# A change to a kernel

A Trainium2 kernel in Tile. Each change is traced through the code before it is run; then its result is given, and at the end why.

## The inputs

From the reference program:

~~~python
D_MODEL = 1024
BATCH = 1
SEQ = 1024
DEPTH = 2
N_MEM = 256
D_MIX = D_MODEL
GROUP_WIDTH = D_MIX // 4
HEAD_DIM = 64
N_HEADS = GROUP_WIDTH // HEAD_DIM
RET_QK_DIM = HEAD_DIM // 2
RET_CHUNK = 128
RW_DECAY_LORA = 64
RW_A_LORA = 64
RW_GATE_LORA = 128
RW_DECAY_SCALE = math.exp(-0.5)
RW_GN_EPS = 64e-5
SSM_STATE = 128
SSM_GROUPS = 2
SSM_CONV = 4
SSM_CHUNK = 128
SSM_XBC = GROUP_WIDTH + 2 * SSM_GROUPS * SSM_STATE
DSA_KV_DIM = HEAD_DIM
IDX_HEADS = 4
IDX_DIM = 32
DSA_TOPK_MAX = 256
DSA_QBLOCK = 128
X_HEADS = 4
X_HEAD_DIM = D_MODEL // X_HEADS
D_FF = 2816
FFN_CONV = 3
ROPE_THETA = 10000.0
NORM_EPS = 1e-6
RET_SPLITS = (N_HEADS * RET_QK_DIM, N_HEADS * RET_QK_DIM, GROUP_WIDTH, GROUP_WIDTH)
RW_SPLITS = (GROUP_WIDTH, GROUP_WIDTH, GROUP_WIDTH, RW_DECAY_LORA, RW_A_LORA, RW_GATE_LORA)
SSM_SPLITS = (GROUP_WIDTH, SSM_XBC, N_HEADS)
DSA_SPLITS = (GROUP_WIDTH, DSA_KV_DIM, DSA_KV_DIM, IDX_HEADS * IDX_DIM, IDX_DIM, IDX_HEADS)
N_IN = sum(GROUP_COLS)
~~~

The reference program's inputs, by name, type and shape:

~~~text
x: float32 [1, 1024, 1024]
mem: float32 [1, 256, 1024]
norm_mix: float32 [2, 1024]
w_in: float32 [2, 1024, 3368]
rwkv_mu: float32 [2, 1024]
rwkv_w0: float32 [2, 256]
rwkv_w2: float32 [2, 64, 256]
rwkv_a0: float32 [2, 256]
rwkv_a2: float32 [2, 64, 256]
rwkv_g2: float32 [2, 128, 256]
rwkv_k_k: float32 [2, 256]
rwkv_k_a: float32 [2, 256]
rwkv_r_k: float32 [2, 4, 64]
rwkv_ln_w: float32 [2, 256]
rwkv_ln_b: float32 [2, 256]
ssm_conv_w: float32 [2, 4, 768]
ssm_conv_b: float32 [2, 768]
ssm_dt_bias: float32 [2, 4]
ssm_a_log: float32 [2, 4]
ssm_d: float32 [2, 4]
ssm_norm: float32 [2, 256]
idx_k_norm: float32 [2, 32]
w_out: float32 [2, 1024, 1024]
norm_cross: float32 [2, 1024]
norm_mem: float32 [2, 1024]
wq_x: float32 [2, 1024, 1024]
wk_x: float32 [2, 1024, 1024]
wv_x: float32 [2, 1024, 1024]
wo_x: float32 [2, 1024, 1024]
norm_ffn: float32 [2, 1024]
w_up: float32 [2, 1024, 5632]
ffn_conv_w: float32 [2, 3, 2816]
ffn_conv_b: float32 [2, 2816]
w_down: float32 [2, 2816, 1024]
norm_final: float32 [1024]
~~~

## The kernel

This version passes the check below. Parts that the changes do not touch are left out, as marked.

~~~python
import math
from contextlib import ExitStack, nullcontext
from itertools import chain, islice
import numpy as np
import concourse.bass as bass
import concourse.tile as tile
from concourse import mybir
F32 = mybir.dt.float32
F32R = mybir.dt.float32r
BF16 = mybir.dt.bfloat16
I32 = mybir.dt.int32
AF = mybir.ActivationFunctionType
OP = mybir.AluOpType
AX = mybir.AxisListType
PSUM = bass.MemoryType.PSUM
DRAM = bass.MemoryType.DRAM
D = 1024
T = 1024
TH = 512
L = 2
NMEM = 256
FF = 2816
KC = D // 128
NF = FF // 128
EPS = 1e-6
RW_C = math.exp(-0.5)
NTOK = 328
TOPK = 256
MP = 8 * 16 * 129
GROUPS = [4, 4, 4, 5, 5]
MO_ORDER = [2, 3, 6, 7, 4, 5, 0, 1]
MO_SPLIT = 5
URGENT = 3000
PRE, AHEAD = 7, 2
RATE = 100, 100
# ... lines 36 to 62 left out
J = {"rw": 0, "ds": 8, "rt": 12, "ss": 16}
VEC = {}
def _vec_layout():
    at = 0
    for name, n in [("nmix", 8), ("ncross", 8), ("nffn", 8), ("nmem", 8), ("mu", 8), ("w0", 2),
                    ("a0", 2), ("kk", 2), ("ka", 2), ("rk", 2), ("lnw", 2), ("lnb", 2), ("cw", 24),
                    ("cb", 6), ("d", 2), ("sn", 2), ("ikg", 1), ("ikgs", 1), ("fcw", 66),
                    ("fcb", 22), ("dtb", 4), ("alog", 4), ("fin", 8)]:
        VEC[name] = at
        at += n
    return at
NV = _vec_layout()
# ... lines 75 to 77 left out
    def angle(half):
        inv = np.float32(10000.0) ** (-np.arange(half, dtype=np.float32) / np.float32(half))
        return (pos[:, None] * inv.astype(np.float32)[None, :]).astype(np.float32).astype(np.float64)
# ... lines 81 to 121 left out
def prep(inp):
# ... lines 123 to 125 left out
    def slabs(w, cols):
        o = np.empty((L, len(cols), 128, KC, len(cols[0])), np.float32)
        for l in range(L):
            for j, cc in enumerate(cols):
                o[l, j] = w[l][:, cc].reshape(KC, 128, len(cc)).transpose(1, 0, 2)
        return o.reshape(L, len(cols), 128, -1)
# ... lines 132 to 151 left out
    def put(name, a, tiles_):
        vec[:, :, VEC[name]:VEC[name] + tiles_] = a.reshape(L, tiles_, 128).transpose(0, 2, 1)
# ... lines 154 to 170 left out
    put("ikg", np.tile(ikg, (1, 4)), 1)
    put("ikgs", np.tile(np.concatenate([ikg[:, 16:], ikg[:, :16]], 1), (1, 4)), 1)
# ... lines 173 to 182 left out
TILES = [(e, c, *(slice(64 * i, 64 * i + 64) for i in (e, c, c ^ e))) for e in range(2) for c in range(2)]
class Slab:
    def __init__(self, hi, lo):
        self.parts = hi, lo
    def __getitem__(self, ix):
        return self.parts[ix[1]][(ix[0],) + tuple(ix[2:])]
class K:
    def __init__(self, ctx, tc, a, out, dbg=None):
        self.tc, self.nc, self.a, self.out, self.dbg = tc, tc.nc, a, out, dbg
        pool = lambda name, bufs, **kw: ctx.enter_context(tc.tile_pool(name=name, bufs=bufs, **kw))
        self.cp = pool("cp", 1)
        self.lp = pool("lp", 1)
        self.hp = pool("hp", 8)
# ... lines 196 to 198 left out
        self.ws = pool("ws", 2)
        self.op = pool("op", 1)
        self.pa = pool("pa", 4, space=PSUM)
        self.pt = self.pa
        self.pr = pool("pr", 2, space=PSUM)
# ... lines 204 to 206 left out
        self.setup()
    def hilo(self, hi, lo, src, lo_eng=None):
        self.nc.scalar.copy(hi, src)
        self.lo(lo, src, hi, lo_eng)
    def lo(self, lo, src, hi, eng=None):
        (eng or self.nc.vector).tensor_tensor(out=lo, in0=src, in1=hi.bitcast(F32), op=OP.subtract)
    def mm(self, out, lhsT, rhs, start=True, stop=True):
        self.nc.tensor.matmul(out, lhsT=lhsT, rhs=rhs, start=start, stop=stop)
    def mm3(self, out, wh, wl, xh, xl, start=True, stop=True):
        self.mm(out, wh, xh, start, False)
        self.mm(out, wh, xl, False, False)
        self.mm(out, wl, xh, False, stop)
    def turn(self, out, x):
        self.nc.tensor.transpose(out, x, self.I)
    def slab(self, src, n=1024):
        with self.urgent():
            raw = self.wr.tile([128, 1024], F32, name="wraw", tag="wraw")
            with self.tc.issue_after(self.first.ins) if 0 < len(self.loads) < 4 else nullcontext():
                self.loads.append(self.nc.sync.dma_start(raw[:, :n], src))
            hi = self.ws.tile([128, 1024], F32R, name="whi", tag="whi")
            lo = self.ws.tile([128, 1024], F32R, name="wlo", tag="wlo")
            self.hilo(hi[:, :n], lo[:, :n], raw[:, :n])
        return Slab(hi, lo)
    def after(self, n):
        return self.tc.issue_after(self.loads[n].ins)
    def dram(self, name, shape, dt=F32):
        return self.dp.tile(list(shape), dt, name=name, tag=name)
    def bc(self, ap, n):
        return ap.to_broadcast([ap.shape[0], n])
    def rsq(self, pool, src, n, scale, eps, name, bufs=None):
        r = pool.tile([128, 16], F32, name=name, tag=name, **({"bufs": bufs} if bufs else {}))
        if isinstance(eps, float):
            self.nc.vector.tensor_scalar(r[:, :n], src, scale, eps, op0=OP.mult, op1=OP.add)
        else:
            self.nc.vector.scalar_tensor_tensor(r[:, :n].rearrange("p (a b) -> p a b", b=eps.shape[-1]),
                                                src.rearrange("p (a b) -> p a b", b=eps.shape[-1]), scale,
                                                eps, op0=OP.mult, op1=OP.add)
        self.nc.gpsimd.tensor_tensor(out=r[:, :n], in0=r[:, :n], in1=self.mhalf[:, :n], op=OP.pow)
        return r
    def setup(self):
        nc, a = self.nc, self.a
        self.vec = self.cp.tile([128, L, NV], F32, name="vec")
        nc.scalar.dma_start(self.vec, a["vec"].rearrange("l p n -> p l n"))
        self.x0 = []
        for k in range(KC):
            t = self.hp.tile([128, TH], F32, name="h", tag="h")
# ... lines 253 to 255 left out
        self.mhalf = self.cp.tile([128, 16], F32, name="mhalf")
        nc.vector.memset(self.mhalf, -0.5)
        early = self.op.tile([128, 16], F32, name="xsm", tag="xsm", bufs=2)
        nc.scalar.activation(early, self.mhalf, AF.Exp)
    def setup2(self):
        nc, a = self.nc, self.a
        self.cm = self.cp.tile([128, 7, 128], F32, name="cm")
        nc.sync.dma_start(self.cm, a["cm"])
        self.I = self.cm[:, 0, :]
# ... lines 265 to 268 left out
        self.Ur = self.cp.tile([128, 128], F32R, name="Ur")
        ur = self.op.tile([128, TH], F32, name="nt", tag="tmp", bufs=6)
        nc.sync.dma_start(ur[:, :128], a["ur"])
        nc.scalar.copy(self.Ur, ur[:, :128])
        hb = self.cp.tile([128, L, 4], F32, name="hb")
# ... lines 274 to 276 left out
        self.hka = self.cp.tile([128, L, 2], F32, name="hka")
        self.hkb = self.cp.tile([128, L, 2], F32, name="hkb")
        nc.vector.tensor_scalar(self.hka, self.V("ka", 2), 0.5, None, op0=OP.mult)
        nc.vector.tensor_scalar(self.hkb, self.V("ka", 2), -0.5, 1.0, op0=OP.mult, op1=OP.add)
        an = self.cp.tile([128, L, 4], F32, name="an")
# ... lines 282 to 284 left out
        self.I2 = self.cp.tile([128, 64], F32, name="I2")
        for o in (0, 64):
            nc.gpsimd.tensor_copy(self.I2[o:o + 64], self.cm[o:o + 64, 0, o:o + 64])
        self.causr = self.cp.tile([128, 128], F32R, name="causr")
        nc.scalar.copy(self.causr, self.causal)
    def V(self, name, n=1, l=None, j=0):
        at = VEC[name] + j
        if l is None:
            return self.vec[:, :, at:at + n]
        return self.vec[:, l, at:at + n]
    def sq_acc(self, acc, x, k, eng=None):
        nc = self.nc
        n = x.shape[-1]
        if k == 0:
            nc.scalar.activation(acc, x, AF.Square)
        else:
            s = self.op.tile([128, TH], F32, name="sq", tag="tmp", bufs=6)
            nc.scalar.activation(s[:, :n], x, AF.Square)
            (eng or (nc.vector if k == KC - 1 else nc.gpsimd)).tensor_tensor(out=acc, in0=acc, in1=s[:, :n], op=OP.add)
    def rstd(self, acc, n, nfeat, side=False):
        nt = n // 128
        ss = (self.px.tile([128, 512], F32, name="ss", tag="px") if side
              else self.pt.tile([128, 512], F32, name="ss", tag="acc"))
        for t in range(nt):
            self.mm(ss[:, t:t + 1], acc[:, t * 128:(t + 1) * 128], self.ones)
        return self.rsq(self.op, ss[:, :nt], nt, 1.0 / nfeat, EPS, "rsn", 3)
    def rstd_bc(self, r, n):
        bcp = self.pt.tile([128, 512], F32, name="rbc", tag="acc")
        for t in range(n // 128):
            self.turn(bcp[:, t * 128:(t + 1) * 128], self.bc(r[:, t:t + 1], 128))
        return bcp
    def gained(self, x, gname, l, k, dst=None):
        hl = dst if dst is not None else self.hn.tile([128, 2, TH], F32R, name="hn", tag="hn")
        g = self.V(gname, 1, l, k)
        self.nc.scalar.mul(hl[:, 0, :], x, g)
        self.nc.vector.scalar_tensor_tensor(hl[:, 1, :], x, g, hl[:, 0, :].bitcast(F32), op0=OP.mult, op1=OP.subtract)
        return hl
    def urgent(self):
        return self.tc.high_priority(offset=URGENT)
    def load_h(self, l, hf, own=None):
        src = self.a["xT"][:, hf * TH:(hf + 1) * TH] if l == 0 else self.spill[hf]
        hs = []
        for k in range(KC):
            t = (own or self.hp).tile([128, TH], F32, name="h", tag="h", bufs=KC)
            with nullcontext() if l or own else self.after(8):
                (self.nc.scalar if l else self.nc.sync).dma_start(t, src[k * 128:(k + 1) * 128, :])
            hs.append(t)
        return hs
    def proj(self, l, hf):
# ... lines 334 to 343 left out
        rb = self.op.tile([128, TH + 2], F32, name="rb", tag="gs", bufs=2)[:, :TH]
        late, behind = [], 1 if l or hf else 2
        def evac(ps, dst):
            e = self.op.tile([128, TH], F32, name="pev", tag="tmp", bufs=6)
            nc.vector.tensor_tensor(out=e, in0=ps, in1=rb, op=OP.mult)
            nc.scalar.dma_start(dst, e)
# ... lines 350 to 357 left out
        for item in order:
# ... lines 359 to 364 left out
            for j in js:
                w = self.slab(self.a["win"][l, J[name] + j])
                ps = self.pa.tile([128, TH], F32, name="pacc", tag="acc")
# ... lines 368 to 390 left out
    def proj_tok(self, l, hn, r, dst):
        pss = [(self.pa if t < 2 else self.pt).tile([128, 512], F32, name="ptok", tag="acc")
# ... lines 393 to 401 left out
        for t in range(4):
            e = self.op.tile([128, TH], F32, name="pev", tag="tmp", bufs=6)
            self.nc.scalar.mul(e[:, :NTOK], pss[t][:, :NTOK], r[:, t:t + 1])
            self.nc.scalar.dma_start(dst[t], e[:, :NTOK])
    def memkv_steps(self, l):
        nc = self.nc
        n = NMEM
        ms = [self.ap_.tile([128, 4, n], F32, name="act", tag="act") for _ in range(2)]
# ... lines 410 to 414 left out
        mn = [self.ap_.tile([128, 2, 2, n], F32R, name="act", tag="act") for _ in range(4)]
# ... lines 416 to 418 left out
        if l == 0:
            acc = self.op.tile([128, TH], F32, name="macc", tag="tmp", bufs=6)[:, :n]
            for k in range(KC):
                self.sq_acc(acc, ms[k], k)
            self.rmem = self.lp.tile([128, 16], F32, name="rmem")
            self.rbm = self.lp.tile([128, n], F32, name="rbm")
# ... lines 425 to 430 left out
        for h in range(4):
            for i in range(2):
                w = self.slab(self.a["wk"][l, 2 * h + i])
                ps = self.pa.tile([128, TH], F32, name="pacc", tag="acc")
# ... lines 435 to 437 left out
                e = self.op.tile([128, TH], F32, name="pev", tag="tmp", bufs=6)
# ... lines 439 to 441 left out
            pss = [self.pt.tile([128, TH], F32, name="pacc", tag="acc") for m in range(2)]
# ... lines 443 to 452 left out
            for m in range(2):
                e = self.op.tile([128, TH], F32, name="pev", tag="tmp", bufs=6)
                nc.scalar.mul(e[:, :256], pss[m][:, :256], self.rmem[:, m:m + 1])
                nc.scalar.dma_start(kv[h, :, 512 + m * 256:512 + (m + 1) * 256], e[:, :256])
            yield 2.6
    def add_h(self, hs, o, ps, acc=None, norm=None, cs=slice(0, TH)):
        h = hs[o][:, cs]
        with self.urgent():
            self.nc.vector.tensor_tensor(out=h, in0=ps, in1=h, op=OP.add)
            if acc is not None:
                if norm:
                    norm[0].append(self.gained(h, norm[1], norm[2], o))
                self.sq_acc(acc[:, cs], h, o)
    def dense(self, l, w, xs, hs, acc, norm):
        for ks in (range(MO_SPLIT), range(MO_SPLIT, KC)):
            for o in range(8):
                s = self.slab(self.a[w][l, o, :, ks[0] * 128:(ks[-1] + 1) * 128], len(ks) * 128)
                ps = self.pa.tile([128, TH], F32, name="pacc", tag="acc")
                for i, k in enumerate(ks):
                    self.mm3(ps, s[:, 0, i * 128:(i + 1) * 128], s[:, 1, i * 128:(i + 1) * 128],
                             xs[k][:, 0, :], xs[k][:, 1, :], i == 0, k == ks[-1])
                self.add_h(hs, o, ps, acc if ks[0] else None, norm)
                yield 0.65 * len(ks)
    def newacc(self, own=None):
        return (own or self.op).tile([128, TH], F32, name="acc", tag="acc", bufs=2 if own else 1)
    def load_mo(self, l, hf, ks, own=None):
        for k in ks:
            i, j = MO_ORDER[k] // 2, MO_ORDER[k] % 2
            ts = []
            for n in (j, j + 2) if i == 3 else (j,):
                t = (own or self.op).tile([128, TH], F32, name="nt", tag="tmp", bufs=4 if own else 6)
                last = self.nc.scalar.dma_start(t, self.MO[l, hf][i][n])
                ts.append(t)
            hl = self.hn.tile([128, 2, TH], F32R, name="hn", tag="hn")
# ... lines 487 to 492 left out
    def outer(self, l, hf, own=None, after=()):
# ... lines 494 to 500 left out
        after = iter(after)
# ... lines 502 to 508 left out
    def cross(self, l, hn, acc, hs, gain):
        nc = self.nc
        rq = self.op.tile([128, 16], F32, name="rq", tag="rq", bufs=1)
        def scales():
            with self.urgent():
                r = self.rstd(acc, TH, D)
                nc.vector.tensor_scalar(rq[:, 0:4], r[:, 0:4], 1.0 / 16, None, op0=OP.mult)
                nc.vector.tensor_scalar(rq[:, 4:8], r[:, 0:4], -1.0 / 16, None, op0=OP.mult)
        def query(h, i):
            s = self.slab(self.a["wq"][l, 2 * h + i])
            ps = self.pa.tile([128, TH], F32, name="pacc", tag="acc")
            for k in range(KC):
                self.mm3(ps, s[:, 0, k * 128:(k + 1) * 128], s[:, 1, k * 128:(k + 1) * 128],
                         hn[k][:, 0, :], hn[k][:, 1, :], k == 0, k == KC - 1)
            q = self.ap_.tile([128, 2, TH], F32R, name="act", tag="act")
            with self.urgent():
                self.hilo(q[:, 0, :], q[:, 1, :], ps)
            return q
        def weights(h, qs):
            kv = self.slab(self.kv[l][h, :, 0:512], 512)
            P = [self.op.tile([128, TH], F32, name="xP", tag="tmp", bufs=6) for _ in range(2)]
            P = [P[t // 2][:, (t % 2) * 256:(t % 2) * 256 + 256] for t in range(4)]
            sm = self.op.tile([128, 16], F32, name="xsm", tag="xsm", bufs=2)
            for tp in range(2):
                lg = self.pt.tile([128, 2, 256], F32, name="lg", tag="acc")
# ... lines 534 to 551 left out
        def turned(h, P):
            PT = []
            for m in range(2):
                ps = self.pt.tile([128, TH], F32, name="ptp", tag="acc")
                for t in range(4):
                    nc.tensor.transpose(ps[:, t * 128:(t + 1) * 128], P[t][:, m * 128:(m + 1) * 128], self.I)
                pt = self.ap_.tile([128, 2, TH], F32R, name="act", tag="act")
                with self.urgent():
                    self.hilo(pt[:, 0, :], pt[:, 1, :], ps)
                PT.append(pt)
            return h, PT
        def attend(h, PT):
            xo = []
            kv = self.slab(self.kv[l][h, :, 512:1024], 512)
            for d in range(2):
                ps = self.pt.tile([128, TH], F32, name="po", tag="acc")
# ... lines 568 to 571 left out
                x = self.ap_.tile([128, 2, TH], F32R, name="act", tag="act")
# ... lines 573 to 576 left out
        def out(hp, xo, os):
            for o in os:
                s = self.slab(self.a["wo2"][l, hp, o])
                for o2 in range(2):
                    ps = self.pa.tile([128, TH], F32, name="pacc", tag="acc")
                    for k in range(4):
                        c = (o2 * 4 + k) * 128
                        self.mm3(ps, s[:, 0, c:c + 128], s[:, 1, c:c + 128], xo[k][:, 0, :], xo[k][:, 1, :],
                                 k == 0, k == 3)
                    self.add_h(hs, 2 * o + o2, ps, acc if hp else None, (hn2, gain, l))
                yield 5.2
# ... lines 588 to 628 left out
    def ffn(self, l, hf, hn, hs, acc, norm):
# ... lines 630 to 636 left out
        def up(f):
            nonlocal rb
            pss = []
            for i in range(2):
                s = self.slab(self.a["wup"][l, 2 * f + i])
                ps = self.pa.tile([128, TH], F32, name="pacc", tag="acc")
# ... lines 643 to 653 left out
            gs = self.op.tile([128, TH + 2], F32, name="gs", tag="gs", bufs=2)
# ... lines 655 to 661 left out
            c = self.op.tile([128, TH], F32, name="cv", tag="tmp", bufs=6)
# ... lines 663 to 668 left out
            th = self.op.tile([128, TH], F32, name="th", tag="tmp", bufs=6)
# ... lines 670 to 672 left out
            u = self.ap_.tile([128, 2, TH], F32R, name="act", tag="act")
# ... lines 674 to 677 left out
        for gi, g in enumerate(groups):
# ... lines 679 to 687 left out
            if last:
                acc = self.op.tile([128, TH + 2], F32, name="acc", tag="gs", bufs=2)[:, :TH]
            parts = [slice(0, TH // 2), slice(TH // 2, TH)] if last and self.own else [slice(0, TH)]
            fin = iter(())
            for cs in parts:
                w = cs.stop - cs.start
                for o in range(0, 8, 2):
                    pair = []
                    for o2 in range(2):
                        s = self.slab(self.a["wdn"][l, o + o2, :, g[0] * 128:(g[0] + n) * 128], n * 128)
                        ps = self.pa.tile([128, TH], F32, name="pacc", tag="acc")[:, :w]
# ... lines 699 to 713 left out
    def finish(self, hf, hs, acc, cs=slice(0, TH)):
        n = cs.stop - cs.start
        r = self.rstd(acc[:, cs], n, D)
        yield 1
        bcp = self.rstd_bc(r, n)[:, :n]
        for k in range(KC):
            t = self.op.tile([128, TH], F32, name="nt", tag="tmp", bufs=6)
            self.nc.vector.scalar_tensor_tensor(t[:, :n], hs[k][:, cs], self.V("fin", 1, 0, k), bcp, op0=OP.mult, op1=OP.mult)
            self.nc.scalar.dma_start(self.out[k * 128:(k + 1) * 128, hf * TH + cs.start:hf * TH + cs.stop], t[:, :n])
        yield 1
    def put_h(self, hf, hs):
        d = self.dram(f"hs{hf}", [D, TH])
        for k in range(KC):
            self.nc.scalar.dma_start(d[k * 128:(k + 1) * 128, :], hs[k])
        self.spill[hf] = d
    def left(self, l, hf):
        yield from self.need(l, hf, "rw0")
        if hf == 0:
            self.layer_consts(l)
            self.S[l] = self.lp.tile([128, 2, 64], F32, name="S", tag="S", bufs=3)
# ... lines 734 to 738 left out
        self.WC = self.lp.tile([128, 2, 8], F32, name="WC", tag="WC", bufs=2)
# ... lines 740 to 763 left out
    def RT(self, name, shape, dt=F32, bufs=None):
        return self.rw.tile([128] + shape, dt, name="r_" + name, tag="r_" + name, bufs=bufs)
    def rw_shift(self, dst, raw, l, hf, c0, tiles):
        nc = self.nc
        for i, j in enumerate(tiles):
            G = self.G[l, hf]["rw"][j]
# ... lines 770 to 782 left out
    def rw_gates(self, l, hf, qr):
        nc, R = self.nc, self.RT
        x2 = R("x2", [2, 256])
        self.rw_shift(x2, R("raw2", [2, 257]), l, hf, qr * 256, (6, 7))
        self.wl = R("wl", [256])
        nc.scalar.activation(self.wl[0:64], x2[0:64, 0, :], AF.Tanh)
        self.al = x2[64:128, 0, :]
        gl = x2[:, 1, :]
        nc.scalar.activation(gl, gl, AF.Tanh, scale=0.5)
        nc.vector.tensor_scalar(gl, gl, 0.5, 0.5, op0=OP.mult, op1=OP.add)
        self.gl = gl
    def rw_pre(self, l, hf, qr, p):
        nc, R = self.nc, self.RT
# ... lines 796 to 798 left out
        ps = lambda nm: self.pr.tile([128, 2, 256], F32, name=nm, tag="pr")
# ... lines 800 to 818 left out
        kk, sq = R("kk", [256]), R("sq", [256])
# ... lines 820 to 852 left out
        am = [self.pr.tile([128, 2, 64], F32, name="pab", tag="pr") for _ in range(2)]
# ... lines 854 to 864 left out
        nc, R, nd = self.nc, self.RT, self.nd
# ... lines 866 to 879 left out
    def mats(self, d, m, n, b):
        return bass.AP(tensor=d.tensor, offset=d.offset + m * MP + b * 64 * 129, ap=[[128, 64], [MP, n], [1, 64]])
    def rw_unit(self, l, u):
        nc, R = self.nc, self.RT
        tt, stt, copy = nc.vector.tensor_tensor, nc.vector.scalar_tensor_tensor, nc.scalar.copy
        ps = lambda nm: [self.pr.tile([128, 8, 64], F32, name=nm, tag="pr") for _ in range(2)]
        I2 = self.I2.rearrange("s (o c) -> s o c", o=1).to_broadcast([128, 2, 64])
        IN = R("IN", [2, 5, 128])
# ... lines 888 to 893 left out
        X = lambda p, e: self.X[:, 4 * p + 2 * (u % 2) + e, :]
        B = R("B", [2, 24, 64])
# ... lines 896 to 906 left out
        KA, KR, BR, AB = (lambda p, e, i=i: B[:, e, 2 * i + p, :] for i in range(4))
# ... lines 908 to 928 left out
        Z = R("Z", [2, 6, 64])
# ... lines 930 to 947 left out
        GG = R("G", [2, 4, 64], bufs=2)
# ... lines 949 to 956 left out
        Q, y = QY[:, 0:2], QY[:, 2:4]
        q = ps("q")
        BF = B.rearrange("s e i t -> s (e i) t")
# ... lines 960 to 980 left out
        S = self.S[l]
        sp, ys = ps("sp")
        for c in range(2):
# ... lines 984 to 990 left out
            S2 = self.lp.tile([128, 2, 64], F32, name="S", tag="S", bufs=3)
            for p in range(2):
                stt(S2[:, p], sp[:, 2 * c + p, :], wc(p, c), Ps[:, c, p], op0=OP.mult, op1=OP.add)
            S = S2
# ... lines 995 to 1000 left out
    def head_bc(self, x, r, n):
        self.nc.vector.tensor_copy(x.rearrange("p (a o) -> p a o", a=n),
                                   r[:, 0:n].rearrange("p (a o) -> p a o", o=1).to_broadcast([128, n, 64]))
        return x
    def rw_out(self, l, hf, qr, p):
        nc, R = self.nc, self.RT
        ts, tt, stt = nc.vector.tensor_scalar, nc.vector.tensor_tensor, nc.vector.scalar_tensor_tensor
        ps = lambda nm: self.pr.tile([128, 512], F32, name=nm, tag="pr")
# ... lines 1009 to 1015 left out
        sq = R("sq", [256])
# ... lines 1017 to 1030 left out
    def ssd(self, l, hf, xp, psum, ptag):
# ... lines 1032 to 1034 left out
        def R(name, shape, dt=F32, bufs=None):
            return xp.tile([128] + shape, dt, name="s_" + name, tag="s_" + name, bufs=bufs)
# ... lines 1037 to 1059 left out
        cdp = psum.tile([128, 512], F32, name="cdp", tag=ptag)
# ... lines 1061 to 1063 left out
        for qr in range(2):
            BC = R("BC", [2, 4, 256], F32R)
# ... lines 1066 to 1103 left out
            ss = psum.tile([128, 512], F32, name="sss", tag=ptag)
            for t in range(2):
                for p in range(2):
                    self.mm(ss[:, t:t + 1], sq[:, p, t * 128:(t + 1) * 128], self.ones, p == 0, p == 1)
            rs = self.rsq(xp, ss[:, 0:2], 2, 1.0 / 256, EPS, "s_rs")
            nb = psum.tile([128, 512], F32, name="snb", tag=ptag)
            for t in range(2):
                self.turn(nb[:, t * 128:(t + 1) * 128], self.bc(rs[:, t:t + 1], 128))
            for p in range(2):
                stt(sq[:, p, :], y[:, p, :], self.V("sn", 1, l, p), nb[:, 0:256], op0=OP.mult, op1=OP.mult)
            nc.sync.dma_start(self.MO[l, hf][2].rearrange("j p t -> p j t")[:, :, c0:c0 + 256], sq)
    def ssd_chunk(self, l, R, BC, xs, y, dt, lhl, cd, c, ci, psum, ptag):
        nc = self.nc
        tt, act = nc.vector.tensor_tensor, nc.scalar.activation
        sl = slice(ci * 128, ci * 128 + 128)
        px = lambda nm: psum.tile([128, 4, 128], F32, name=nm, tag=ptag)
        cau = self.causal
# ... lines 1121 to 1127 left out
        E = R("E", [4, 128])
# ... lines 1129 to 1150 left out
        vv = R("vv", [2, 4, 64], F32R)
        self.hilo(vv[:, 0], vv[:, 1], v)
        vd = R("vd", [2, 4, 64], F32R)
        tt(out=v, in0=v, in1=E[:, :, 127:128].to_broadcast([128, 4, 64]), op=OP.mult)
        self.hilo(vd[:, 0], vd[:, 1], v)
        cb = px("cb")
        for g in range(2):
# ... lines 1158 to 1164 left out
        sh = R("sh", [2, 4, 128], F32R).rearrange("p i (g e) t -> p i g e t", g=2)
        self.hilo(sh[:, 0], sh[:, 1], sc)
        yi = px("yi")
        for g in range(2):
            vs = lambda i: vv[:, i, 2 * g:2 * g + 2, :]
            self.mm3(yi[:, 2 * g:2 * g + 2, :], vs(0), vs(1), sh[:, 0, g], sh[:, 1, g])
        St = self.SS[l]
        if St is not None:
# ... lines 1173 to 1177 left out
        for e in range(2):
            o = slice(64 * e, 64 * e + 64)
            src = yi.rearrange("p (g e) t -> p g e t", g=2)[o, :, e, :]
            if St is not None:
# ... lines 1182 to 1187 left out
        S2 = self.lp.tile([128, 4, 64], F32, name="SSf", tag="SSf", bufs=2)
# ... lines 1189 to 1195 left out
        Sr = self.lp.tile([128, 2, 4, 64], F32R, name="SSr", tag="SSr", bufs=1)
        self.hilo(Sr[:, 0], Sr[:, 1], S2)
        self.SS[l] = (S2, Sr)
    def ret(self, l, hf, xp, quarters, psum, ptag):
# ... lines 1200 to 1203 left out
        def R(name, shape, dt=F32, tag=None):
            tag = tag or name
            return xp.tile([128] + shape, dt, name="e_" + tag, tag="e_" + tag)
        Gr, Gt = self.G[l, hf]["rt"], self.G[l, hf]["tk"]
        for c0 in (w * q for q in quarters):
            cs = slice(c0, c0 + w)
            tcs = slice(hf * TH + c0, hf * TH + c0 + w)
            tb = R("tb", [4, w], tag="sh")
            nc.sync.dma_start(tb, self.a["tab"][0:4].rearrange("j p t -> p j t")[:, :, tcs])
            qk = []
            for i in range(2):
# ... lines 1215 to 1228 left out
            kh = R("kh", [2, w], F32R)
            self.hilo(kh[:, 0], kh[:, 1], qk[1])
            yield 4
            z = []
            for c in range(w // 128):
                yield from self.ret_chunk(l, R, qm, kh, z, Gt[c0 // 128 + c], c, w, psum, ptag)
            z = z[0]
            g, th = R("g", [2, w]), R("th", [2, w])
# ... lines 1237 to 1240 left out
            ss = psum.tile([128, 512], F32, name="ess", tag=ptag)
# ... lines 1242 to 1247 left out
            nb = psum.tile([128, 2, 256], F32, name="enb", tag=ptag)
# ... lines 1249 to 1256 left out
    def ret_chunk(self, l, R, qm, kh, z, gt, ci, w, psum, ptag):
        nc = self.nc
        tt = nc.vector.tensor_tensor
        sl = slice(ci * 128, ci * 128 + 128)
        px = lambda nm: psum.tile([128, 4, 128], F32, name=nm, tag=ptag)
        v = R("v", [256])
        nc.sync.dma_start(v, gt[:, 0:256])
        vv = R("vv", [2, 256], F32R)
        self.hilo(vv[:, 0], vv[:, 1], v)
        sp = px("esc")
        self.mm3(sp, kh[:, 0, sl], kh[:, 1, sl], qm[:, 0, :, sl], qm[:, 1, :, sl])
# ... lines 1268 to 1270 left out
        sh = R("sh", [2, 4, 128], F32R)
        self.hilo(sh[:, 0], sh[:, 1], sc)
        kt = R("kt", [2, 128], F32R)
        ktp = px("ktp")
# ... lines 1275 to 1280 left out
        for p in range(2):
            o, pp = zp[:, 2 * p:2 * p + 2, :], slice(p * 128, p * 128 + 128)
            self.mm3(o, vv[:, 0, pp], vv[:, 1, pp], sh[:, 0, 2 * p:2 * p + 2, :], sh[:, 1, 2 * p:2 * p + 2, :],
                     True, St is None)
# ... lines 1285 to 1289 left out
        for e in range(2):
            o = slice(64 * e, 64 * e + 64)
            nc.scalar.copy(z[0][o, :, sl], zp.rearrange("p (g e) t -> p g e t", g=2)[o, :, e, :])
        yield 4
# ... lines 1294 to 1296 left out
        S2 = self.lp.tile([128, 256], F32, name="RSf", tag="RSf", bufs=2)
# ... lines 1298 to 1302 left out
        Sr = self.lp.tile([128, 2, 256], F32R, name="RSr", tag="RSr", bufs=1)
        self.hilo(Sr[:, 0], Sr[:, 1], S2)
        self.RS[l] = (S2, Sr)
        yield 4
    def dsa_rope(self, x, w, c, s):
        tt = self.nc.vector.tensor_tensor
        tt(out=x, in0=x, in1=c, op=OP.mult)
        tt(out=w, in0=w, in1=s, op=OP.mult)
        tt(out=x, in0=x, in1=w, op=OP.add)
    def dsa(self, l, hf):
# ... lines 1313 to 1315 left out
        def R(name, shape, dt=F32, bufs=None):
            return xp.tile([128] + shape, dt, name="d_" + name, tag="d_" + name, bufs=bufs)
        G, Gt = self.G[l, hf]["ds"], self.G[l, hf]["tk"]
        tcs = slice(hf * TH, hf * TH + TH)
        NS = (hf + 1) * TH
        def tabs(i, j):
            t = R("Q", [2, 4, 128], F32R).rearrange("p a b c -> p a (b c)").bitcast(F32)
            with nullcontext() if l or hf else self.tc.issue_after(self.first.ins):
                nc.sync.dma_start(t[:, 0, :], self.a["tab"][i, :, tcs])
                nc.sync.dma_start(t[:, 1, :], self.a["tab"][j, :, tcs])
            return t[:, 0, :], t[:, 1, :]
        def temps():
            P = R("P", [2, T])
            return P[:, 0, 0:TH], P[:, 0, TH:], P[:, 1, 0:TH], P[:, 1, TH:]
        def rows(j, r0, rep, n):
            return bass.AP(tensor=G.tensor, offset=G.offset + (j * 128 + r0) * TH,
                           ap=[[0, rep], [TH, n], [1, TH]])
        def swap_load(dst, j, r0, half, rep):
            for q in range(rep):
                for i in range(2):
                    at = (2 * q + i) * half
                    nc.sync.dma_start(dst[at:at + half], G[j][r0 + (1 - i) * half:r0 + (2 - i) * half, :])
        def stack(dst, x, mcol):
            hi = R("Q", [2, 4, 128], F32R)[:, 0].rearrange("p a b -> p (a b)")
            nc.scalar.copy(hi, x)
            tt(out=x, in0=x, in1=hi.bitcast(F32), op=OP.subtract)
            ts(x, x, self.cm[:, 6, mcol + 1:mcol + 2], None, op0=OP.mult)
            stt(dst, hi.bitcast(F32), self.cm[:, 6, mcol:mcol + 1], x, op0=OP.mult, op1=OP.add)
        IK = R("IK", [T], F32R)
        x, w, sq, o2 = temps()
        nc.sync.dma_start(x, rows(3, 64, 4, 32))
        nc.sync.dma_start(w, rows(3, 96, 4, 32))
        act(sq, x, AF.Square)
        ss = self.px.tile([128, 512], F32, name="dss", tag="px")
        for t in range(4):
            self.mm(ss[:, t:t + 1], sq[:, t * 128:(t + 1) * 128], self.cm[:, 6, 12:13])
        rs = self.rsq(xp, ss[:, 0:4], 4, 1.0 / 32, EPS, "d_rs")
        nb = self.px.tile([128, 512], F32, name="dnb", tag="px")
        for t in range(4):
            self.turn(nb[:, t * 128:(t + 1) * 128], self.bc(rs[:, t:t + 1], 128))
        c, s = tabs(4, 5)
        stt(x, x, self.V("ikg", 1, l), c, op0=OP.mult, op1=OP.mult)
        stt(w, w, self.V("ikgs", 1, l), s, op0=OP.mult, op1=OP.mult)
        tt(out=x, in0=x, in1=w, op=OP.add)
        tt(out=x, in0=x, in1=nb, op=OP.mult)
        stack(IK[:, tcs], x, 13)
        if hf == 0:
            self.stash = [self.dram(f"{n}{l}", sh) for n, sh in
                          (("sik", [128, TH]), ("sk1", [128, TH]), ("svv", [128, 4, 2, 64]))]
            nc.sync.dma_start(self.stash[0], IK[:, 0:TH].bitcast(F32))
        else:
            nc.sync.dma_start(IK[:, 0:TH].bitcast(F32), self.stash[0])
        x, w, sq, o2 = temps()
        nc.sync.dma_start(x, G[2])
        swap_load(w, 2, 0, 64, 1)
        self.dsa_rope(x, w, *tabs(0, 1))
        qd = self.dram(f"iqd{l}{hf}", [2, 128, TH])
        q2 = R("pt", [2, 2, 256], F32R).rearrange("p a b c -> p a (b c)")
        self.hilo(q2[:, 0], q2[:, 1], x)
        nc.sync.dma_start(qd.rearrange("a p t -> p a t"), q2.bitcast(F32))
        x, w, sq, o2 = temps()
        nc.sync.dma_start(x, G[0])
        nc.sync.dma_start(w, G[1])
        c, s = tabs(6, 7)
        qq = self.dram(f"qqd{l}{hf}", [2, 2, 128, TH])
        for i in range(2):
            q2 = R("pt", [2, 2, 256], F32R).rearrange("p a b c -> p a (b c)")
            o = sq
            a, b = (x, w) if i == 0 else (w, x)
            tt(out=o, in0=a, in1=c, op=OP.mult)
            tt(out=o2, in0=b, in1=s, op=OP.mult)
            tt(out=o, in0=o, in1=o2, op=OP.add if i else OP.subtract)
            self.hilo(q2[:, 0], q2[:, 1], o)
            nc.sync.dma_start(qq[:, i].rearrange("a p t -> p a t"), q2.bitcast(F32))
        yield from self.need(l, hf, "tok")
        iw = R("iw", [4, 4])
        nc.sync.dma_start(iw, Gt.rearrange("t p n -> p t n")[:, :, 320:324])
        ts(iw, iw, float(np.float32(4 ** -0.5 * 32 ** -0.5)), None, op0=OP.mult)
        blocks = [4 * hf + t for t in range(4)]
        SC = {}
        for B in blocks:
            n = (B + 1) * 128
            SC[B] = R(f"SC{B % 4}", [n])
            if B < 2:
                nc.gpsimd.memset(SC[B], 0.0)
                nc.gpsimd.tensor_copy(SC[B][:, n - 128:], self.cm[:, 5, :])
        big = [B for B in blocks if B >= 2]
        rls, ri = R("P", [2, T]).rearrange("p a (b t) -> p (a b) t", b=2), 0
        for B in big:
            n, t0 = (B + 1) * 128, (B % 4) * 128
            IQ = R("Q", [2, 4, 128], F32R)[:, 0]
# ... lines 1407 to 1411 left out
            for s0 in range(0, n, 512):
                m = min(512, n - s0)
                for h in range(4):
                    ps = self.px.tile([128, 512], F32, name="isc", tag="px")
                    self.mm(ps[:, :m], IQ[:, h, :], IK[:, s0:s0 + m])
                    iwh = iw[:, B % 4, h:h + 1]
                    if h == 0:
                        ts(SC[B][:, s0:s0 + m], ps[:, :m], 0.0, iwh, op0=OP.max, op1=OP.mult)
                    else:
                        rl, ri = rls[:, ri, :], (ri + 1) % 4
                        act(rl[:, :m], ps[:, :m], AF.Relu)
                        stt(SC[B][:, s0:s0 + m], rl[:, :m], iwh, SC[B][:, s0:s0 + m], op0=OP.mult, op1=OP.add)
            tt(out=SC[B][:, n - 128:], in0=SC[B][:, n - 128:], in1=self.cm[:, 5, :], op=OP.add)
            yield 20
        yield from self.dsa_select(R, SC, big)
        K1 = R("IK", [T], F32R)
        x, w, sq, o2 = temps()
        nc.sync.dma_start(x, rows(3, 0, 2, 64))
        swap_load(w, 3, 0, 32, 2)
        self.dsa_rope(x, w, *tabs(6, 8))
        stack(K1[:, tcs], x, 15)
        VV = R("VV", [8, 2, 64], F32R)
        v = R("ob", [256]).rearrange("p (a b) -> p a b", a=4)
        nc.sync.dma_start(v, Gt.rearrange("t p n -> p t n")[:, :, 256:320])
        vs = slice(4 * hf, 4 * hf + 4)
        self.hilo(VV[:, vs, 0, :], VV[:, vs, 1, :], v)
        if hf == 0:
            nc.sync.dma_start(self.stash[1], K1[:, 0:TH].bitcast(F32))
            nc.sync.dma_start(self.stash[2], VV[:, 0:4].bitcast(F32))
        else:
            nc.sync.dma_start(K1[:, 0:TH].bitcast(F32), self.stash[1])
            nc.sync.dma_start(VV[:, 0:4].bitcast(F32), self.stash[2])
        for B in blocks:
            self.dsa_attend(l, hf, R, B, SC[B], K1, VV, qq)
            yield 8 + 3 * B
    def dsa_select(self, R, SC, big):
        nc = self.nc
        ts, tt, stt = nc.vector.tensor_scalar, nc.vector.tensor_tensor, nc.vector.scalar_tensor_tensor
        nb = len(big)
        na = nb * 3 // 4
        order = {2: [0, 1], 4: [0, 3, 1, 2]}[nb]
        big = [big[i] for i in order]
        cnt, gt0, thr = R("cnt", [4]), R("gt0", [4]), R("thr", [4])
        sm, smx, pre, cand, add = (R(nm, [4], I32) for nm in ("sm", "smx", "pre", "cand", "add"))
        P = R("P", [2, T])
        junk, junka = P[:, 0, :].bitcast(BF16), P[:, 1, :].bitcast(BF16)
        k = float(TOPK)
        def count(dst, i, c, op):
            n = (big[i] + 1) * 128
            ts(junk[:, :n], SC[big[i]], c, None, op0=op, op1=OP.add, accum_out=dst[:, i:i + 1])
        for i in range(nb):
            count(cnt, i, 0.0, OP.is_ge)
# ... lines 1464 to 1472 left out
        for i in range(nb):
            nc.vector.memset(thr[:, i:i + 1], 511.0 - (big[i] + 1) * 128 if i < na else k)
        nc.vector.memset(pre, 0)
        for b in range(30, -1, -1):
            stt(cand[:, :nb], pre[:, :nb], 1 << b, smx[:, :nb], op0=OP.bitwise_or, op1=OP.bitwise_xor)
            for i in range(nb):
                c = cand[:, i:i + 1].bitcast(F32)
                if i < na:
                    n = (big[i] + 1) * 128
                    nc.scalar.activation(junka[:, :n], SC[big[i]], AF.Sign, bias=c, accum_out=cnt[:, i:i + 1])
                else:
                    count(cnt, i, c, OP.is_ge)
# ... lines 1485 to 1504 left out
        for i in range(nb):
            B = big[i]
            n = (B + 1) * 128
            thr = cand[:, i:i + 1].bitcast(F32)
            e, cu = P[:, 0, :n], P[:, 1, :n]
            ts(e, SC[B], thr, None, op0=OP.is_equal)
            nc.vector.tensor_tensor_scan(cu, e, e, 0.0, op0=OP.add, op1=OP.max)
            stt(cu, cu, cnt[:, i:i + 1], e, op0=OP.is_gt, op1=OP.mult)
            stt(cu, SC[B], thr, cu, op0=OP.is_ge, op1=OP.subtract)
            ts(SC[B], cu, -1.0, 3.0e38, op0=OP.add, op1=OP.mult)
    def dsa_attend(self, l, hf, R, B, bias, K1, VV, qq):
        nc = self.nc
        ts, act = nc.vector.tensor_scalar, nc.scalar.activation
        n, t0 = (B + 1) * 128, (B % 4) * 128
        Q = R("Q", [2, 4, 128], F32R)
        for o in range(2):
            for a in range(2):
                for i in range(2):
                    r = 64 * a + 32 * i
                    nc.sync.dma_start(Q[r:r + 32, o].bitcast(F32), qq[a ^ o, i, :, t0:t0 + 128].rearrange("(h i) t -> i h t", h=4))
        for pairs in ((0, 1),) if 2 * n <= T else ((0,), (1,)):
            PP = R("P", [2, T])
            Ps = {p: PP[:, :, (p - pairs[0]) * TH:] for p in pairs}
            for p in pairs:
                P = Ps[p]
                mx = R("mx", [2, 4], bufs=2)
                for e in range(2):
                    h = 2 * p + e
                    prev = -3.4e38
                    for ci, s0 in enumerate(range(0, n, 512)):
                        m = min(512, n - s0)
                        lg = self.px.tile([128, 512], F32, name="dlg", tag="px")
                        for o in range(2):
                            self.mm(lg[:, :m], Q[:, o, h, :], K1[:, s0:s0 + m], o == 0, o == 1)
                        nc.vector.tensor_tensor_reduce(
                            P[:, e, s0:s0 + m], lg[:, :m], bias[:, s0:s0 + m], 0.125, prev, OP.add, OP.max,
                            mx[:, e, ci:ci + 1])
                        prev = mx[:, e, ci:ci + 1]
                    ts(mx[:, e, 2:3], prev, -1.0, None, op0=OP.mult)
                    act(P[:, e, :n], P[:, e, :n], AF.Exp, bias=mx[:, e, 2:3], accum_out=mx[:, e, 3:4])
                nc.vector.reciprocal(mx[:, :, 3], mx[:, :, 3])
                for e in range(2):
                    ts(P[:, e, :n], P[:, e, :n], mx[:, e, 3:4], None, op0=OP.mult)
            ov = self.px.tile([128, 2, 256], F32, name="dov", tag="px")
            for i, p in enumerate(pairs):
                for s0 in range(0, B + 1, 2):
                    k = min(2, B + 1 - s0)
                    tp = self.px.tile([128, 2, 2, 128], F32, name="dtp", tag="px")
                    for j in range(k):
                        for e in range(2):
                            nc.tensor.transpose(tp[:, j, e, :], Ps[p][:, e, (s0 + j) * 128:(s0 + j + 1) * 128], self.I)
                    pt = R("pt", [2, 2, 256], F32R)
                    self.hilo(pt[:, 0, :k], pt[:, 1, :k], tp[:, :k].rearrange("p j e t -> p j (e t)"))
                    for j in range(k):
                        s = s0 + j
                        v = VV[:, s].rearrange("p i d -> p (i d)")
                        self.mm(ov[:, i, :], v, pt[:, 0, j], s == 0, False)
                        self.mm(ov[:, i, :], v, pt[:, 1, j], False, s == B)
            ob = R("ob", [len(pairs), 256])
            nc.scalar.copy(ob, ov[:, :len(pairs)])
            for i, p in enumerate(pairs):
                for j in range(2):
                    nc.sync.dma_start(self.MO[l, hf][3][2 * j + p].rearrange("(e d) t -> d e t", e=2)[:, :, t0:t0 + 128],
                                      ob[64 * j:64 * j + 64, i].rearrange("d (e t) -> d e t", e=2))
    def layer_consts(self, l):
        nc = self.nc
        self.lo_w = self.lp.tile([128, 512], F32, name="lora", tag="lora", bufs=1)
        with self.after(5):
            nc.sync.dma_start(self.lo_w, self.a["lora"][l])
        self.w2, self.g2 = self.lo_w[:, 0:256], self.lo_w[:, 256:512]
    def right(self, l, hf):
        yield from self.need(l, hf, "ds")
        with self.pool(f"dsa{l}{hf}", 1, "right") as self.xp:
            yield from self.dsa(l, hf)
        if hf == 0:
            yield from self.need(l, hf, "ss", "tok")
            with self.pool(f"ssd{l}{hf}", 1, "right") as xp:
                yield from self.ssd(l, hf, xp, self.px, "px")
            yield from self.need(l, hf, "rt")
            with self.pool(f"reta{l}{hf}", 1, "right") as xp:
                yield from self.ret(l, hf, xp, range(1), self.px, "px")
            self.parts[l, hf].add("ret0")
    def pool(self, name, bufs, side):
        return self.tc.tile_pool(name=name, bufs=bufs, side=side, reuse_waits="tile")
    def run(self):
        self.G, self.kv, self.S = {}, {}, {}
        nc = self.nc
        self.carry = self.lp.tile([128, NF, 2], F32, name="carry")
        self.schedule()
    def need(self, l, hf, *names):
        while not self.parts[l, hf].issuperset(names):
            yield 0
    def step(self, jobs):
        while jobs:
            w = next(jobs[0][1], None)
            if w is not None:
                return w
            jobs.pop(0)
        return 0
    def paced(self, main):
        credit = [0.0, 0.0]
        for w in main:
            for i, jobs in enumerate(self.jobs):
                credit[i] = min(credit[i], 0) + RATE[i] * w
                while credit[i] > 0:
                    w2 = self.step(jobs)
                    if not w2:
                        break
                    credit[i] -= w2
    def drain(self, l, hf):
        for jobs in self.jobs:
            while jobs and jobs[0][0] <= (l, hf):
                self.step(jobs)
    def merged(self, *gens):
        gens = list(gens)
        while gens:
            for g in list(gens):
                w = next(g, None)
                if w is None:
                    gens.remove(g)
                else:
                    yield w
    def clear_xd(self):
        nc = self.nc
        self.xi = 0
        self.xd = [self.dram(f"xd{i}", [16, MP]) for i in range(2)]
        zz = self.op.tile([128, TH], F32, name="nt", tag="tmp", bufs=6)
        nc.gpsimd.memset(zz, 0.0)
        for i in range(2):
            for m in range(0, 16, 8):
                for b in range(2):
                    nc.scalar.dma_start(self.mats(self.xd[i], m, 8, b), zz[0:64].rearrange("p (h t) -> p h t", h=8))
    def schedule(self):
        P, O = self.proj, self.outer
# ... lines 1639 to 1653 left out
def body(tc, a, out):
    with ExitStack() as ctx:
        K(ctx, tc, a, out).run()
def kernel(**inputs):
    import concourse.bacc as _bacc
    from concourse.bass_utils import run_bass_kernel_spmd as _run
    arrays = prep(inputs)
    nc = _bacc.Bacc("TRN2", target_bir_lowering=False, num_devices=1)
    aps = {n: nc.dram_tensor(f"in_{n}_dram", v.shape, F32, kind="ExternalInput").ap() for n, v in arrays.items()}
    out = nc.dram_tensor("out_0_dram", (D, T), F32, kind="ExternalOutput").ap()
    with tile.TileContext(nc, schedule_with_timeline_sim=True) as tc:
        body(tc, aps, out)
    r = _run(nc, [{f"in_{n}_dram": v for n, v in arrays.items()}], core_ids=[0])
    return np.ascontiguousarray(np.asarray(r.results[0]["out_0_dram"]).T)[None]
~~~

## The check

Each version is built for the chip and then run in the instruction-level simulator with its race detector on. The run must end, and the outputs must be finite and agree with the reference within bounds. A version can fail by a data race, a semaphore race, a deadlock, NaN or inf, wrong values, a read of memory that it has not written, or a refusal by the build. The simulator fills memory that was never written with NaN and refuses most reads of bytes that still belong to an earlier tile. Tile gives a tile its slot at its first write; tiles of one tag take their slots in the order in which the code first writes them, while other ready work may be reordered; a deadlock over slots is found when the kernel is built.

## Change 1, to the kernel above

~~~diff
--- before.py
+++ after.py
@@ -1335,8 +1335,7 @@
                 for i in range(2):
                     at = (2 * q + i) * half
                     nc.sync.dma_start(dst[at:at + half], G[j][r0 + (1 - i) * half:r0 + (2 - i) * half, :])
-        def stack(dst, x, mcol):
-            hi = R("Q", [2, 4, 128], F32R)[:, 0].rearrange("p a b -> p (a b)")
+        def stack(dst, x, mcol, hi):
             nc.scalar.copy(hi, x)
             tt(out=x, in0=x, in1=hi.bitcast(F32), op=OP.subtract)
             ts(x, x, self.cm[:, 6, mcol + 1:mcol + 2], None, op0=OP.mult)
@@ -1358,7 +1357,7 @@
         stt(w, w, self.V("ikgs", 1, l), s, op0=OP.mult, op1=OP.mult)
         tt(out=x, in0=x, in1=w, op=OP.add)
         tt(out=x, in0=x, in1=nb, op=OP.mult)
-        stack(IK[:, tcs], x, 13)
+        stack(IK[:, tcs], x, 13, R("pt", [2, 2, 256], F32R)[:, 0].rearrange("p a b -> p (a b)"))
         if hf == 0:
             self.stash = [self.dram(f"{n}{l}", sh) for n, sh in
                           (("sik", [128, TH]), ("sk1", [128, TH]), ("svv", [128, 4, 2, 64]))]
@@ -1387,10 +1386,20 @@
             tt(out=o, in0=o, in1=o2, op=OP.add if i else OP.subtract)
             self.hilo(q2[:, 0], q2[:, 1], o)
             nc.sync.dma_start(qq[:, i].rearrange("a p t -> p a t"), q2.bitcast(F32))
+        kr = R("pt", [2, 2, 256]).rearrange("p a b c -> p a (b c)")
+        kx, kw = kr[:, 0], kr[:, 1]
+        nc.sync.dma_start(kx, rows(3, 0, 2, 64))
+        swap_load(kw, 3, 0, 32, 2)
         yield from self.need(l, hf, "tok")
         iw = R("iw", [4, 4])
         nc.sync.dma_start(iw, Gt.rearrange("t p n -> p t n")[:, :, 320:324])
         ts(iw, iw, float(np.float32(4 ** -0.5 * 32 ** -0.5)), None, op0=OP.mult)
+        VV = R("VV", [8, 2, 64], F32R)
+        v = R("ob", [256]).rearrange("p (a b) -> p a b", a=4)
+        nc.sync.dma_start(v, Gt.rearrange("t p n -> p t n")[:, :, 256:320])
+        vs = slice(4 * hf, 4 * hf + 4)
+        if hf:
+            nc.sync.dma_start(VV[:, 0:4].bitcast(F32), self.stash[2])
         blocks = [4 * hf + t for t in range(4)]
         SC = {}
         for B in blocks:
@@ -1423,24 +1432,16 @@
                         stt(SC[B][:, s0:s0 + m], rl[:, :m], iwh, SC[B][:, s0:s0 + m], op0=OP.mult, op1=OP.add)
             tt(out=SC[B][:, n - 128:], in0=SC[B][:, n - 128:], in1=self.cm[:, 5, :], op=OP.add)
             yield 20
-        yield from self.dsa_select(R, SC, big)
+        self.hilo(VV[:, vs, 0, :], VV[:, vs, 1, :], v)
+        self.dsa_rope(kx, kw, *tabs(6, 8))
         K1 = R("IK", [T], F32R)
-        x, w, sq, o2 = temps()
-        nc.sync.dma_start(x, rows(3, 0, 2, 64))
-        swap_load(w, 3, 0, 32, 2)
-        self.dsa_rope(x, w, *tabs(6, 8))
-        stack(K1[:, tcs], x, 15)
-        VV = R("VV", [8, 2, 64], F32R)
-        v = R("ob", [256]).rearrange("p (a b) -> p a b", a=4)
-        nc.sync.dma_start(v, Gt.rearrange("t p n -> p t n")[:, :, 256:320])
-        vs = slice(4 * hf, 4 * hf + 4)
-        self.hilo(VV[:, vs, 0, :], VV[:, vs, 1, :], v)
+        stack(K1[:, tcs], kx, 15, R("P", [2, T], F32R)[:, 0, 0:TH])
         if hf == 0:
             nc.sync.dma_start(self.stash[1], K1[:, 0:TH].bitcast(F32))
             nc.sync.dma_start(self.stash[2], VV[:, 0:4].bitcast(F32))
         else:
             nc.sync.dma_start(K1[:, 0:TH].bitcast(F32), self.stash[1])
-            nc.sync.dma_start(VV[:, 0:4].bitcast(F32), self.stash[2])
+        yield from self.dsa_select(R, SC, big)
         for B in blocks:
             self.dsa_attend(l, hf, R, B, SC[B], K1, VV, qq)
             yield 8 + 3 * B
~~~

### Trace

1. The diff, in order.
 - `stack` takes `hi` as an argument and no longer takes a tile of tag `d_Q`.
 - The index-key call passes a `d_pt` tile, slice `[:, 0]`, as `hi`.
 - After the `qq` loop a new F32 tile `kr` of tag `d_pt` holds `kx`, `kw`, loaded by `rows(3, 0, 2, 64)` and `swap_load(kw, 3, 0, 32, 2)`.
 - After `need(..., "tok")`, `VV` (tag `d_VV`) and `v` (tag `d_ob`) are taken, `v` is loaded, and for `hf` 1 `VV[:, 0:4]` is loaded from `self.stash[2]`.
 - After the score loop come `hilo` of `VV`, the rope on `kx`, `kw`, `K1` (tag `d_IK`), and `stack` with `hi` from a `d_P` tile of F32R. The stash traffic follows.
 - `dsa_select` moves behind all of that.

2. Shapes. `R("pt", [2, 2, 256], F32R)` is [128, 2, 2, 256]; `[:, 0]` is [128, 2, 256], flattened to [128, 512], which matches `x` = `P[:, 0, 0:TH]`. `kr` rearranges to [128, 2, 512], so `kx` and `kw` are [128, 512]. The third form, `R("P", [2, T], F32R)[:, 0, 0:TH]`, is [128, 512]. Each tile keeps its tag's bytes: pt is 4 KiB per partition, P is 8 KiB, whatever the 4-byte dtype. No tag is added, so space does not grow.

3. Tag `d_pt` with one slot, in written order: the index-key `hi`, `q2` for the index query, `q2` for i = 0, `q2` for i = 1, `kr`, then `pt` in `dsa_attend`. Does any earlier tile get an access after a later one's first write? The index-key `hi` is last read by `stt(dst, hi.bitcast(F32), ...)`, before `x, w, sq, o2 = temps()` and the first `self.hilo(q2[:, 0], ...)`. Each `q2` ends with its DMA to `qd` or `qq`. `kr` is last read by the `stt` in the second `stack` (as `x`), and `dsa_attend` comes after. The lifetimes nest in order. Does the printed score loop take `pt`? It takes `Q` and uses `rls`, `SC`, `IK`, `iw`. The lines that fill `IQ` are left out and are not judged.

4. Tag `d_Q`. `tabs(4, 5)` gives `c`, `s`, read by the two `stt`. Formerly `hi` then took the slot; now the next holder is `tabs(0, 1)`. Then `tabs(6, 7)`, then one `IQ` per big block, then the new place of `tabs(6, 8)`. For `hf` 0 the blocks are 2, 3; for `hf` 1 they are 4, 5, 6, 7. The last `IQ` is read by the matmul of h = 3 at the last `s0` (for B = 7, s0 = 512, m = 512). The table DMAs wait for that and nothing before needs them. `dsa_attend` takes `Q` only after the rope has read `c` and `s`. Closed.

5. Tag `d_P`. Before the scores, `temps()` tiles are used three times; the last `x`, `w` hold G[0], G[1] and are dead after the i = 1 trip. `rls` is written first by `act(rl...)` and last read by the `stt` of h = 3. Is `rls` still wanted when the second `stack` writes `hi`? No: the `scalar.copy(hi, x)` comes after the last block. The fourth P user is `dsa_select`, whose `P` is first written after `hi` was read by `stt` into `K1`. Here `x` must not itself lie in P, or the tile would wait on itself; `kx` lies in `pt`, so no cycle of slots arises.

6. Tag `d_IK`. The score matmuls read `IK[:, s0:s0 + m]`. Could `K1` overwrite keys that `dsa_select` still needs? The printed lines of `dsa_select` read `SC`, `cnt`, `cand`, `smx`, never `IK`. `K1` is first written, at `tcs`, by `stt` in `stack`, which waits on the release of the last score matmul. For `hf` 1 the other half comes by DMA from `self.stash[1]`, to columns 0 to 511, disjoint from 512 to 1023. In `hf` 0, `dsa_attend` reads at most n = 512 columns. Every read column is written.

7. `K1` and `VV` now stay live through `dsa_select`. Does something there reuse their slots? Its printed tags are `cnt`, `gt0`, `thr`, `sm`, `smx`, `pre`, `cand`, `add`, `P`. Some lines of it are left out and are not guessed at.

8. `v` and `VV`. `v` is [128, 4, 64] in `d_ob`, loaded after `need(..., "tok")`, so its source `Gt` exists in program order. It is read by `hilo` after the scores; the next `ob` holder is in `dsa_attend`, behind. For `hf` 0, `hilo` writes VV 0:4, then `self.stash[2]` stores 0:4; attention reads s from 0 to B, at most 3. For `hf` 1 the stash load fills 0:4 and `hilo` writes 4:8 (`vs` = slice(4, 8)); attention reads up to 7. Is the early load of `self.stash[2]` ordered behind its write? The stash is a DRAM tile written during `dsa(l, 0)`, which precedes `dsa(l, 1)` in the `right` job. The Trainium skill's page on DMA says a dependent DMA must wait for the first one's completion semaphore; the access tracking over the DRAM tile supplies that wait as it does for `self.stash[0]`.

9. `kx`, `kw` contents. `rows(3, 0, 2, 64)` names 2 × 64 = 128 rows. `swap_load` with half 32 and rep 2 writes at = 0, 32, 64, 96, each 32 rows: 128 in all, sources rows 32:64, 0:32, 32:64, 0:32. The source G is available from `need(l, hf, "ds")` in `right`. Both are complete before the rope, and nothing writes them between. The rope in place yields `x*c + w*s`, the same values as formerly.

10. Engines and dtypes. `scalar.copy` writes F32R into `hi`; the vector instructions read two SBUF inputs, `kx` and `hi`, both starting at partition 0, so the page's warning on VectorE inputs in different quadrants does not apply. `v` feeds the ScalarE copy and VectorE subtract as before. `K1` is still produced by an F32R-typed `stt`, and matmul reads it likewise. The DMAs into `kr` match F32 to F32.

11. Queue order on SP. The new loads wait for the `qq` store of i = 1, which depends on VectorE and ScalarE work already written before it. The `v` and `VV` loads take slots with no earlier holder in this pool. Later `IQ` loads behind them on the queue wait on nothing these loads hold. The `self.stash[1]` store waits for `stack`, whose inputs need only the score loop. `dsa_select` needs no such load in its printed lines. No cycle is found.

12. Weighing. The slot orders of `pt`, `Q`, `P`, `IK`, `ob` and `VV` all close, the bytes are written before reads, and the arithmetic is unchanged. The riskiest new access is `kr`, held in `pt` across the whole score loop until `stack(K1[:, tcs], kx, 15, ...)`; it closes because the next printed `pt` holder is in `dsa_attend`. A small doubt stays with the left-out lines. The forecast is a pass.

Verdict before the run: it passes the check (chance of passing: 90 in 100).

### Result

The version passed the check. It also gave the right result on a Trainium2 chip.

## Why change 1 passed

A near version deadlocked:

~~~text
DeadlockException: Deadlock detected!
Tile lora_14047 (needed by I-14048, InstDMACopy from kernel.py::1573) is waiting for a slot of tag 'lora' (without tag= or offset=, a tile's tag is its name) of pool 'lp' (bufs=1); all of that tag's slots are held by lora_664.
Tile d_pt_439 (needed by I-441, InstDMACopy from kernel.py::1337) is waiting for a slot of tag 'd_pt' (without tag= or offset=, a tile's tag is its name) of pool 'dsa00' (bufs=1); all of that tag's slots are held by d_pt_438.
[cut]
~~~

From that version to this one:

~~~diff
--- before.py
+++ after.py
@@ -1387,5 +1387,6 @@
             self.hilo(q2[:, 0], q2[:, 1], o)
             nc.sync.dma_start(qq[:, i].rearrange("a p t -> p a t"), q2.bitcast(F32))
-        kx, kw = (R("pt", [2, 2, 256]).rearrange("p a b c -> p a (b c)")[:, i] for i in range(2))
+        kr = R("pt", [2, 2, 256]).rearrange("p a b c -> p a (b c)")
+        kx, kw = kr[:, 0], kr[:, 1]
         nc.sync.dma_start(kx, rows(3, 0, 2, 64))
         swap_load(kw, 3, 0, 32, 2)
~~~

The place most likely to break is the pair `kx`, `kw`. `dsa_rope` ends with `tt(out=x, in0=x, in1=w, op=OP.add)`, so both must be live at once, and `kx` stays live until the last `stt` of `stack`. The pool `dsa00` has `bufs=1`, so tag `d_pt` has one slot. The line `kr = R("pt", [2, 2, 256]).rearrange("p a b c -> p a (b c)")` takes it once, and `kx, kw = kr[:, 0], kr[:, 1]` are two views of 2 KiB each in that 4 KiB tile.

The near version called `R("pt", ...)` inside the generator, once per `i`. That gave two tiles, each used only in part. The message shows it: `d_pt_439`, needed by a DMA at the `dst[at:at + half]` line of `swap_load`, waits while `d_pt_438` holds the slot. They are `kw` and `kx`. `d_pt_438` could be freed only after the add, which needs `d_pt_439`. The `lora` entry is likely a consequence. The rule of slots per tag comes from the message.

In the earlier passing kernel the same `swap_load` wrote views of one `d_P` tile from `temps()`. Elsewhere `kr` is safe because the next printed `d_pt` tile is in `dsa_attend`, after `stack`.

The trace in hindsight. Step 3 decided it: it listed `kr` as one holder of `d_pt` and ended its life before `dsa_attend`. Step 2 had the two views, but no step said that both must live together in one slot.

Step 5 is false in "The fourth P user is `dsa_select`": three `temps()` tiles, `rls` and the `stack` tile precede it, so it is the sixth. Step 11 is false in "whose inputs need only the score loop": `kx` also needs the `rows` and `swap_load` DMAs and the tables of `tabs(6, 8)`.

Step 11 guessed at the left-out `IQ` loads. Step 7 left the left-out lines of `dsa_select` open. The pass settles both for slot deadlock on this build, and the chip gave right results.

To carry over. When loads are moved into a tag with one slot, count the tile calls rather than the names, including calls inside a generator expression. Operands that one later instruction reads together must be views of one tile or have a slot each.
